# A change to a kernel

A Trainium2 kernel in raw Bass. Each change is traced through the code before it is run; then its result is given, and at the end why.

## The inputs

From the reference program:

~~~python
D_MODEL = 1024
BATCH = 1
SEQ = 256
DEPTH = 2
GRID_W = 64
CTX_LEN = 256
N_MOD = 9
D_FF = 2816
EPS = 1e-6
ROPE_BASE = 10000.0
RET_WIDTH = D_MODEL // 2
RET_HEADS = 4
RET_HEAD_DIM = RET_WIDTH // RET_HEADS
RET_CHUNK = 128
S5_WIDTH = D_MODEL - RET_WIDTH
S5_GROUP = 16
S5_GROUPS = S5_WIDTH // S5_GROUP
S5_STATE = 64
S5_DT_MIN = 0.001
S5_DT_MAX = 0.1
AB_IN_WIDTH = 4 * RET_WIDTH + S5_WIDTH
NA_HEADS = 16
NA_HEAD_DIM = D_MODEL // NA_HEADS
NA_KH_MAX = 8
NA_KW = 16
NA_QBLOCK_W = 16
NA_KSPAN_W = 2 * NA_KW
NEG_INF = -1e30
kernel_name = "hybrid_retention_s5_natten_macaron_dit"
~~~

The reference program's inputs, by name, type and shape:

~~~text
x: float32 [1, 256, 1024]
c: float32 [1, 1024]
ctx: float32 [1, 256, 1024]
c_ctx: float32 [1024]
w_mod: float32 [2, 1024, 9216]
b_mod: float32 [2, 9216]
norm_g: float32 [2, 3, 1024]
ffn_w1: float32 [2, 2, 1024, 5632]
ffn_w2: float32 [2, 2, 2816, 1024]
w_in_ab: float32 [1, 1024, 2560]
w_out_ab: float32 [1, 1024, 1024]
ret_decay_logit: float32 [1, 2, 4]
s5_lam_re: float32 [1, 2, 32, 64]
s5_lam_im: float32 [1, 2, 32, 64]
s5_log_dt: float32 [1, 2, 32]
s5_b_re: float32 [1, 2, 32, 64, 16]
s5_b_im: float32 [1, 2, 32, 64, 16]
s5_c_re: float32 [1, 2, 32, 16, 64]
s5_c_im: float32 [1, 2, 32, 16, 64]
s5_d: float32 [1, 512]
s5_glu_w: float32 [1, 512, 512]
s5_glu_b: float32 [1, 512]
na_w_qkv: float32 [1, 1024, 3072]
na_w_o: float32 [1, 1024, 1024]
na_rpb: float32 [1, 16, 15, 31]
final_g: float32 [1024]
~~~

## The kernel

This version passes the check below. Parts that the changes do not touch are left out, as marked.

~~~python
from contextlib import ExitStack
import numpy as np
import concourse.bass as bass
from concourse import mybir
F32 = mybir.dt.float32
F32R = mybir.dt.float32r
ALU = mybir.AluOpType
ACT = mybir.ActivationFunctionType
AX = mybir.AxisListType
P = 128
D = 1024
KT = D // P
NCTX = 256
NLAT = 256
T = NCTX + NLAT
HALVES = ((0, 0, NCTX), (1, NCTX, T))
FF = 2816
BLOCKS = (12, 10)
N_MOD = 9
# ... lines 20 to 24 left out
CHUNKS = N_MOD * KT
UNITS_MOD = CHUNKS
FIRST_UNITS = KT
# ... lines 28 to 35 left out
BASE, SIZE, ORDER = {}, {}, []
_n = 0
for _name, _count in SEGMENTS:
    BASE[_name], SIZE[_name] = _n, _count
# ... lines 40 to 42 left out
MOD_BESIDE = {"ffn0.up0": (8, 2, 1, 5), "ffn0.down0": (18, 1, 0, 4), "ffn0.up1": (22, 2, 0, 5),
# ... lines 44 to 47 left out
for _name in ORDER:
    if _name in MOD_BESIDE:
        MOD_LOADS[_name] = tuple(_at)
        for _slot in range(MOD_BESIDE[_name][1]):
# ... lines 52 to 58 stand in the diff
KSCALE = float(P) ** -0.5
STATE = ("lre", "lim", "ldt", "k", "r", "t", "dt", "a", "u", "sin", "shalf", "em1", "rad", "cm1", "cos", "nre",
         "wre", "wim", "x0", "x1", "x2", "l0r", "l0i", "l1r", "l1i", "l2r", "l2i", "l3r", "l3i", "l4r", "l4i")
C_IDENT, C_SWAP, C_COS, C_SIN, C_STEP, C_WINDOW = 0, 128, 256, 512, 768, 896
C_END = 960
# ... lines 64 to 90 left out
def weight_tiles(x):
# ... lines 92 to 94 left out
    for f in range(4):
# ... lines 96 to 98 left out
        down = x["ffn_w2"][f // 2, f % 2]
        put(f"ffn{f}.down0", column_tiles(down[:BLOCKS[0] * P], P))
        put(f"ffn{f}.down1", column_tiles(down[BLOCKS[0] * P:], P))
    w_in = column_tiles(x["w_in_ab"][0], 256)
# ... lines 103 to 107 left out
    for n, segment in enumerate(("na_q", "na_k", "na_v")):
# ... lines 109 to 111 left out
def laid_out(x):
    out = {"tiles": weight_tiles(x)}
    out["h"] = np.concatenate([x["ctx"][0], x["x"][0]]).T.reshape(KT, P, T).transpose(1, 0, 2)
    cond = np.stack([x["c_ctx"], x["c"][0]])
# ... lines 116 to 125 stand in the diff
    out["s5_rows"] = np.stack([by_state(a) for a in (x["s5_lam_re"][0], x["s5_lam_im"][0], dt)], 1).reshape(P, 96)
    skip = np.zeros((32, 16, 32), np.float32)
    skip[np.arange(32), :, np.arange(32)] = x["s5_d"][0].reshape(16, 32).T
    out["s5_skip"] = skip.reshape(32, 512)
    b = np.stack([x["s5_b_re"][0], x["s5_b_im"][0]]).reshape(2, 2, 16, 2, 64, 16)
    out["s5_b"] = b.transpose(3, 4, 0, 2, 1, 5).reshape(P, 1024)
# ... lines 132 to 139 left out
def program(nc, i, out):
    with ExitStack() as ctx:
        def sem(name):
            return ctx.enter_context(nc.semaphore(name))
        def sbuf(name, shape, dt=F32, scope=ctx):
            return scope.enter_context(nc.sbuf_tensor(name, shape, dt))
        const = sbuf("const", [P, C_END])
        ones = sbuf("ones", [P, P])
        eps = sbuf("eps", [P, 1])
        mean_c = sbuf("mean_c", [P, 1])
        warm = sbuf("warm", [P, 1])
        std = sbuf("std", [P, 4])
        total = sbuf("total", [P, 4])
        rstd = sbuf("rstd", [P, 4])
        h = sbuf("h", [P, KT, T])
        a_hi = sbuf("a_hi", [P, KT, T], F32R)
        a_lo = sbuf("a_lo", [P, KT, T], F32R)
        w_raw = sbuf("w_raw", [P, 2, 2048])
        w_hi = sbuf("w_hi", [P, 2, 2048], F32R)
        w_lo = sbuf("w_lo", [P, 2, 2048], F32R)
        columns = sbuf("columns", [P, COLUMNS])
        bias_mod, gains, glu_b = columns[:, C_BIAS:C_GAIN], columns[:, C_GAIN:C_GLU], columns[:, C_GLU:C_COND]
        cond = sbuf("cond", [P, 2, D])
        half_pi = sbuf("half_pi", [P, 1])
        magic = sbuf("magic", [P, 1])
        cond_k = sbuf("cond_k", [P, KT, 2])
        modv = sbuf("modv", [P, 2 * CHUNKS, 2])
        mod_acc = sbuf("mod_acc", [P, 2, 2, 2])
        gain = sbuf("gain", [P, 2, KT])
        sq = sbuf("sq", [P, 2, T])
        sq_acc = sbuf("sq_acc", [P, T])
        stat = sbuf("stat", [P, 2 * 2 * 2 * (P + 1)])
        scaled = sbuf("scaled", [P, 2, T])
        normed = sbuf("normed", [P, 2, T])
        gate = sbuf("gate", [P, 2, KT])
# ... lines 175 to 181 stand in the diff
            g_lo = sbuf("g_lo", [P, BLOCKS[0], T], F32R, ffn)
            sil = sbuf("sil", [P, 2, T], F32, ffn)
            gated = sbuf("gated", [P, 2, T], F32, ffn)
            with ExitStack() as mod:
# ... lines 186 to 195 stand in the diff
            us = sbuf("us", [P, 16, P], F32, even)
            qk = sbuf("qk", [P, 8, T], F32, even)
            vtok = sbuf("vtok", [P, 4, 512], F32, even)
# ... lines 199 to 230 left out
        with ExitStack() as na:
            q_t = sbuf("q_t", [P, KT, NLAT], F32, na)
            k_t = sbuf("k_t", [P, KT, T], F32, na)
            v_tok = sbuf("v_tok", [P, 4, D], F32, na)
            prob_t = sbuf("prob_t", [P, 4, T], F32, na)
            diag = sbuf("diag", [P, 4, P], F32, na)
            negmax = sbuf("negmax", [P, UNITS], F32, na)
# ... lines 238 to 244 stand in the diff
        hi_ready, lo_ready = sem("hi_ready"), sem("lo_ready")
# ... lines 246 to 254 stand in the diff
        total_ready, std_ready = sem("total_ready"), sem("std_ready")
        rstd_ready, rstd_spread = sem("rstd_ready"), sem("rstd_spread")
        scaled_ready, a_hi_ready = sem("scaled_ready"), sem("a_hi_ready")
        a_ready, gain_ready = sem("a_ready"), sem("gain_ready")
        g_hi_ready, normed_lat = sem("g_hi_ready"), sem("normed_lat")
        dve_chain = sem("dve_chain")
        final_ready = sem("final_ready")
        s5_sem = {n: sem("s5_" + n) for n in (
# ... lines 263 to 272 left out
        NORM_OF = (0, 2, 3, 5)
        FFN_T0 = (0, 0, 0, NCTX)
        NORM_T0 = (0, 0, 0, 0, 0, NCTX, NCTX)
        AFTER_NORM = ("ffn0.up0", "s5_in", "ffn1.up0", "ffn2.up0", "na_k", "ffn3.up0")
# ... lines 277 to 293 left out
            return 0 if norm == 0 else (KT - 1 if "down" in last_h_tile(norm) else KT - 2)
        def last_h_tile(norm):
            return {1: "ffn0.down1", 2: "ab_out", 3: "ffn1.down1", 4: "ffn2.down1", 5: "na_out", 6: "ffn3.down1"}[norm]
# ... lines 297 to 310 left out
        def early(value, n):
            return isinstance(value, int) and value < n
        def mod_at(segment, it, slot):
            first, per, begin, count = MOD_BESIDE.get(segment, (0, 0, 0, 0))
# ... lines 315 to 325 left out
        def c_products(engine, b, to, x):
            qd = slice(4 * b, 4 * b + 4)
            for n, (p, z) in enumerate(x):
                c = c_in[:, p, qd, :].rearrange("p c (a k) -> p c a k", a=1).broadcast_to([P, 4, 4, 16])
                l = pows[:, z, qd, :].rearrange("p c (n a) -> p c n a", a=1).broadcast_to([P, 4, 4, 16])
                ins = engine.tensor_tensor(to[n].rearrange("p (c n k) -> p c n k", c=4, n=4), c, l, ALU.mult)
            return ins
        def c_combine(engine, b, ri, of, op):
            for g in range(2):
                at = slice(64 * g, 64 * g + 64)
                ins = engine.tensor_tensor(cp[at, b % 2, :, ri, 1:9, 16 * g:16 * g + 16],
# ... lines 337 to 358 left out
                             ).then_inc(na_sem["bias"], 16)
        @block.sync
        def _(sp):
            def fetch_mod(segment, it, slot):
# ... lines 363 to 365 left out
                per, begin = MOD_BESIDE[segment][1:3]
                sp.wait_ge(mod_ready, u if per == 1 or early(it, begin + 1) else u - 1)
                src = i["w_mod"][bass.ds(u, 1)].rearrange("a p c -> (a p) c")
                sp.dma_start(mod_raw[:, slot].rearrange("p a c -> p (a c)"), src).then_inc(mod_in[slot], 16)
            def fetch_weights(n, size, slot):
                if not early(n, 2):
                    sp.wait_ge(lo_ready, n - 1)
                src = i["tiles"][bass.ds(n, 1), :, 0:size].rearrange("a p c -> (a p) c")
                sp.dma_start(w_raw[:, slot, 0:size], src).then_inc(w_in[slot], 16)
# ... lines 375 to 406 stand in the diff
                    sp.dma_start(c_in[:].rearrange("p n c k -> p (n c k)"), i["s5_c"]).then_inc(s5_sem["loads"], 16)
                if its > 2:
                    with sp.Fori(1, its - 1) as it:
# ... lines 410 to 412 left out
            for k in range(KT):
                sp.wait_ge(final_ready, k + 1)
                sp.dma_start(out[k], out_t[:, k, :]).then_inc(out_stored, 16)
            sp.wait_ge(out_stored, 16 * KT)
        @block.scalar
        def _(act):
            def split_hi(n, size, slot):
                act.wait_ge(w_in[slot], 8 * (n + 2 - slot))
                if not early(n, 2):
                    act.wait_ge(pe_done, n - 1)
                nc.scalar.activation(w_hi[:, slot, 0:size], w_raw[:, slot, 0:size], ACT.Copy).then_inc(hi_ready, 1)
            def up(segment):
                t0 = FFN_T0[int(segment[3])]
                opens = segment in AFTER_NORM
                def finish(it, slot):
                    act.wait_ge(pe_done, BASE[segment] + 2 * it + slot + 1)
                    nc.scalar.activation(sil[:, slot, t0:T], ps[slot][:, 0, t0:T], ACT.Silu).then_inc(sil_ready, 1)
                    act.wait_ge(ps_free[slot], BASE[segment] // 2 + it + 1)
                    g = g_hi[:, bass.ds(2 * it + slot, 1), t0:T].rearrange("p a t -> p (a t)")
                    nc.scalar.activation(g, gated[:, slot, t0:T], ACT.Copy).then_inc(g_hi_ready, 1)
                def body(it, last):
                    for slot in range(2):
                        nxt = width(segment) if not (last and slot) else width(segment_of(BASE[segment] + SIZE[segment]))
                        split_hi(BASE[segment] + 2 * it + slot + 1, nxt, 1 - slot)
                        finish(it, slot)
                if opens:
# ... lines 439 to 463 stand in the diff
                nxt = segment_of(BASE[segment] + SIZE[segment])
                k_norm = NORM_BESIDE.get(segment)
                tiles = SIZE[segment]
                def step(t, slot, first=False):
                    if segment == "ab_out" and t == 0:
                        pass
# ... lines 470 to 494 left out
            def norm(k_norm):
                t0 = NORM_T0[k_norm]
                c0 = t0 // P
                nc.scalar.activation(warm[:], eps[:], ACT.Sqrt)
                for k in range(norm_first(k_norm), KT):
                    square(k_norm, k, k % 2)
                act.wait_ge(total_ready, k_norm + 1)
# ... lines 502 to 518 stand in the diff
                        ins = nc.scalar.activation(a_hi[:, k, b:e], scaled[:, k % 2, b:e], ACT.Identity,
                                                   bias=modv[:, col(k_norm, 0) + k, half:half + 1],
                                                   scale=gain[:, half, k:k + 1])
                    ins.then_inc(a_hi_ready, 1)
# ... lines 523 to 530 stand in the diff
                    act.wait_ge(S["act"], 1)
                    nc.scalar.activation(q_("t"), q_("r"), ACT.Tanh, scale=0.5).then_inc(S["tanh"], 1)
                if t == 1:
                    act.wait_ge(S["act"], 2)
                    nc.scalar.activation(q_("t"), q_("a"), ACT.Tanh, scale=0.5).then_inc(S["tanh"], 1)
                    nc.scalar.activation(q_("sin"), q_("u"), ACT.Sin, scale=TWO_PI).then_inc(S["sin"], 1)
                    nc.scalar.activation(q_("shalf"), q_("u"), ACT.Sin, scale=TWO_PI / 2).then_inc(S["sin"], 1)
# ... lines 538 to 543 left out
            def mixer0():
                S, R = s5_sem, ret_sem
# ... lines 546 to 588 left out
                def scan_rates(pair):
                    if pair >= 2:
                        act.wait_ge(S["scan"], pair - 1)
                    for d in range(2):
                        ins = nc.scalar.activation(rates[:, pair % 2, d, :, 1:P],
                                                   ones[:, 1:P].rearrange("p (a j) -> p a j", a=1).broadcast_to([P, 2, P - 1]), ACT.Copy,
                                                   scale=r4[:, 2 * pair + d:2 * pair + d + 1])
                    ins.then_inc(S["rates"], 1)
                def sines(b):
# ... lines 598 to 601 left out
                    nc.scalar.activation(tcos[:, b % 2], tcos[:, b % 2], ACT.Sin, bias=half_pi[:, 0:1],
                                         scale=-TWO_PI).then_inc(S["tables"], 1)
# ... lines 604 to 699 left out
            def mixer1():
# ... lines 701 to 737 left out
                def high(tile):
                    act.wait_ge(N["o"], 4 * tile + 4)
                    nc.scalar.activation(
                        a_hi[:, tile, NCTX:T].rearrange("p (r c) -> p r c", c=GRID_W),
                        bank[tile % 2][:, 0:NLAT].rearrange("p (r c) -> p r c", c=GRID_W)[:, :, ::-1],
                        ACT.Copy).then_inc(N["hi"], 1)
                exps(0)
                exps(1)
                for j in range(PAIRS):
                    copy_turned(j)
                    if j + 2 < PAIRS:
                        exps(j + 2)
                    if j >= 2 and j % 2 == 0:
# ... lines 751 to 767 stand in the diff
            norm(6)
        @block.vector
        def _(dve):
            chain = [0]
            def link(ins):
                chain[0] += 1
                ins.then_inc(dve_chain, 1)
                dve.wait_ge(dve_chain, chain[0])
            def split_lo(n, size, slot):
                dve.wait_ge(hi_ready, n + 1)
# ... lines 778 to 784 stand in the diff
                        between()
                    if n >= 2:
                        dve.wait_ge(mod_summed, done + n - 1)
                    nc.vector.scalar_tensor_tensor(junk[:, v], raw[:, c], 1.0, cond[:, v], ALU.mult, ALU.mult,
                                                   accum_out=mod_acc[:, acc, c, v:v + 1]).then_inc(mod_summed, 1)
                dve.wait_ge(mod_summed, done + 4)
                at = bass.ds(2 * u, 2)
                nc.vector.tensor_tensor(modv[:, at, :], mod_acc[:, acc],
                                        bias_mod[:, at].rearrange("p (m a) -> p m a", a=1).broadcast_to([P, 2, 2]),
                                        ALU.add).then_inc(mod_ready, 1)
            def mod_beside(segment, it, slot, between):
# ... lines 796 to 799 left out
                begin = MOD_BESIDE[segment][2]
                dve.wait_ge(mod_in[slot], 16 * (MOD_LOADS[segment][slot] + it + 1 - begin))
                mod_unit(u, mod_raw[:, slot], mod_junk, slot, between)
            def up(segment):
                t0 = FFN_T0[int(segment[3])]
                opens = segment in AFTER_NORM
# ... lines 806 to 809 left out
                def low(j, slot):
                    dve.wait_ge(g_hi_ready, g_base(segment) + j + 1)
                    hi, lo = [x[:, bass.ds(j, 1), t0:T].rearrange("p a t -> p (a t)") for x in (g_hi, g_lo)]
# ... lines 813 to 822 left out
                if opens:
                    split_lo(BASE[segment] + 2, width(segment), 0)
                    gating(0, 0)
                    low(0, 0)
# ... lines 827 to 834 stand in the diff
                low(SIZE[segment] - 1, 1)
            def residual(n, slot, at, pair, t0, gated_by=gate):
                dve.wait_ge(pe_done, n + 1)
                for m in range(pair):
                    for half, b, e in halves(t0):
                        ins = nc.vector.scalar_tensor_tensor(
# ... lines 841 to 844 left out
            def down(segment):
# ... lines 846 to 872 left out
            def norm(k_norm):
                t0 = NORM_T0[k_norm]
                g = (k_norm // 3) * 24 + (k_norm % 3) * KT
                dve.wait_ge(mod_ready, (col(k_norm, 1) + KT) // 2)
                for v in range(2):
# ... lines 878 to 886 stand in the diff
                dve.wait_ge(rstd_spread, k_norm + 1)
                scale(0)
                scale(1)
                for k in range(KT):
                    dve.wait_ge(scaled_ready, KT * k_norm + min(k + 2, KT))
                    if t0 == 0:
                        link(nc.vector.tensor_scalar(normed[:, k % 2, 0:NCTX], scaled[:, k % 2, 0:NCTX], gain[:, 0, k:k + 1],
                                                     modv[:, col(k_norm, 0) + k, 0:1], ALU.mult, ALU.add))
                    dve.wait_ge(normed_lat, KT * k_norm + k + 1)
                    nc.vector.tensor_tensor(a_lo[:, k, t0:T], normed[:, k % 2, t0:T], a_hi[:, k, t0:T].bitcast(F32),
                                            ALU.subtract).then_inc(a_ready, 1)
                    if k < KT - 2:
# ... lines 899 to 908 stand in the diff
            def prepare(tile):
                S = s5_sem
                mul, add, sub = ALU.mult, ALU.add, ALU.subtract
                def tt(o, a, b, op):
                    link(nc.vector.tensor_tensor(q_(o), q_(a), q_(b), op))
# ... lines 914 to 1021 left out
            def mixer0():
                S, R = s5_sem, ret_sem
# ... lines 1024 to 1037 left out
                def build_w(b):
# ... lines 1039 to 1046 left out
                    for n, (x, z) in enumerate(((0, 0), (1, 1), (0, 1), (1, 0))):
                        ins = nc.vector.tensor_tensor(o[n], bs[x], ls[z], mul)
# ... lines 1049 to 1052 left out
                    for ri, op in ((0, sub), (1, add)):
                        for g in range(2):
                            at = slice(64 * g, 64 * g + 64)
                            ins = nc.vector.tensor_tensor(wb[at, :, ri, :, 16 * g:16 * g + 16],
# ... lines 1057 to 1126 left out
                def mask(hd):
# ... lines 1128 to 1134 left out
                    for t in range(2):
                        at = d[:, 0, 384 * t:384 * t + P]
                        ins = nc.vector.tensor_tensor(at, at, const[:, C_IDENT:C_IDENT + P], add)
# ... lines 1138 to 1165 left out
                for m in range(4):
                    ins = nc.vector.tensor_tensor(a_lo[:, 4 + m, :], y[:, m, :], a_hi[:, 4 + m, :].bitcast(F32), sub)
# ... lines 1168 to 1210 left out
            def mixer1():
# ... lines 1212 to 1262 left out
                low(PAIRS // 2 - 1)
                pair_down("na_out", 4, NCTX)
# ... lines 1265 to 1288 stand in the diff
            root_mean(6)
            dve.wait_ge(rstd_spread, 7)
            for k in range(KT):
                nc.vector.scalar_tensor_tensor(out_t[:, k, :], h[:, k, NCTX:T], gains[:, 48 + k:49 + k],
                                               ps_sum[:, NCTX:T], ALU.mult, ALU.mult).then_inc(final_ready, 1)
        @block.gpsimd
        def _(pool):
            def add_squares(k_norm):
                t0 = NORM_T0[k_norm]
                pool.wait_ge(sq_summed, KT * k_norm)
                for k in range(1, KT - 2):
# ... lines 1300 to 1302 left out
                    nc.gpsimd.tensor_tensor(sq_acc[:, t0:T], sq[:, 0, t0:T] if k == 1 else sq_acc[:, t0:T],
                                            sq[:, k % 2, t0:T], ALU.add).then_inc(sq_summed, 2 if k == 1 else 1)
            def mixer0():
# ... lines 1306 to 1310 left out
                pool.wait_ge(pe_done, BASE["s5_in"])
                nc.gpsimd.memset(rates[:, :, :, :, 0:1], 0.0)
# ... lines 1313 to 1318 stand in the diff
                if f == 1:
                    mixer0()
                if f == 3:
                    mixer1()
                if f:
                    add_squares(NORM_OF[f])
            add_squares(6)
        @block.tensor
        def _(pe):
            def turn(dst, src, n=P):
                return pe.transpose(dst, src, const[0:n, C_IDENT:C_IDENT + n])
            def three(dst, w, x, start, stop_, before_lo=None):
                pe.matmul(dst, w[1], x[0], start=start, stop=False)
                pe.matmul(dst, w[0], x[0], start=False, stop=False)
                if before_lo:
                    before_lo()
                return pe.matmul(dst, w[0], x[1], start=False, stop=stop_)
            def up(segment):
                t0 = FFN_T0[int(segment[3])]
                def body(it):
                    for slot in range(2):
                        pe.wait_ge(lo_ready, BASE[segment] + 2 * it + slot + 1)
                        pe.wait_ge(ps_free[slot], BASE[segment] // 2 + it)
                        w = [x[:, slot].rearrange("p (k h f) -> p k h f", k=KT, h=2) for x in (w_hi, w_lo)]
                        for k in range(KT):
                            for m in range(2):
                                mm = three(ps[slot][:, m, t0:T], [x[:, k, m] for x in w],
# ... lines 1346 to 1352 stand in the diff
            def down(segment):
                f, b = int(segment[3]), int(segment[-1])
                t0, K = FFN_T0[f], BLOCKS[b]
                g_end = g_base(segment) + K
                with pe.Fori(0, SIZE[segment] // 2) as it:
                    for slot in range(2):
                        pe.wait_ge(lo_ready, BASE[segment] + 2 * it + slot + 1)
                        pe.wait_ge(ps_free[slot], BASE[segment] // 2 + it)
                        pe.wait_ge(g_split, g_end - 2)
                        w = [x[:, slot, 0:K * P].rearrange("p (k f) -> p k f", k=K) for x in (w_hi, w_lo)]
                        for k in range(K):
                            if k == K - 2:
                                pe.wait_ge(g_split, g_end)
                            mm = three(ps[slot][:, 0, t0:T], [x[:, k] for x in w],
                                       (g_hi[:, k, t0:T], g_lo[:, k, t0:T]), k == 0, k == K - 1)
# ... lines 1368 to 1389 stand in the diff
                    mm = pe.matmul(ps_sum[:, t * P:(t + 1) * P], rstd[:, t:t + 1].broadcast_to([P, P]),
                                   const[:, C_IDENT:C_IDENT + P], start=True, stop=True)
                mm.then_inc(rstd_spread, 1)
            def opening(k_norm):
                segment, t0 = AFTER_NORM[k_norm], FFN_T0[int(AFTER_NORM[k_norm][3])] if "ffn" in AFTER_NORM[k_norm] else 0
# ... lines 1395 to 1397 left out
                for slot, k in order:
# ... lines 1399 to 1405 left out
                    for m in range(2):
                        lo = (lambda: pe.wait_ge(a_ready, KT * k_norm + k + 1)) if slot == 0 and m == 0 else None
# ... lines 1408 to 1411 left out
            def mixer0():
                S, R = s5_sem, ret_sem
# ... lines 1414 to 1642 left out
            def mixer1():
# ... lines 1644 to 1691 left out
                        scores_of(j + 2)
                    if j:
                        outputs_of(j - 1)
# ... lines 1695 to 1717 stand in the diff
                if f == 3:
                    mixer1()
                if f:
                    norm(NORM_OF[f])
                    spread(NORM_OF[f])
# ... lines 1723 to 1742 left out
~~~

## The check

Each version is built for the chip and then run in the instruction-level simulator with its race detector on. The run must end, and the outputs must be finite and agree with the reference within bounds. A version can fail by a data race, a semaphore race, a deadlock, NaN or inf, wrong values, a read of memory that it has not written, or a refusal by the build. The simulator fills memory that was never written with NaN and refuses most reads of bytes that still belong to an earlier tile.

## Change 1, to the kernel above

~~~diff
--- before.py
+++ after.py
@@ -52,7 +52,8 @@
             _at[_slot] += MOD_BESIDE[_name][3]
 BIAS_BESIDE = ("na_q", "na_v")
 C_BIAS, C_GAIN, C_GLU, C_COND = 0, 2 * CHUNKS, 2 * CHUNKS + 56, 2 * CHUNKS + 60
-COLUMNS = 2 * CHUNKS + 76
+C_PICK = C_COND + 2 * KT
+COLUMNS = C_PICK + 2
 MAGIC = 1.5 * 2 ** 23
 LN2_HI, LN2_LO = 0.693359375, -2.12194440e-4
 TWO_PI = float(np.nextafter(np.float32(2 * np.pi), np.float32(0)))
@@ -116,10 +117,12 @@
     out["cond"] = np.repeat(cond.reshape(1, 2 * D), P, 0)
     out["columns"] = np.concatenate(
         [by_partition(x["b_mod"]), by_partition(x["norm_g"]), by_partition(x["final_g"]), by_partition(x["s5_glu_b"]),
-         cond.reshape(2, KT, P).transpose(2, 1, 0).reshape(P, 2 * KT)], 1)
+         cond.reshape(2, KT, P).transpose(2, 1, 0).reshape(P, 2 * KT),
+         (np.arange(P)[:, None] % 32 == np.arange(2)).astype(np.float32)], 1)
     out["w_mod"] = (x["w_mod"].transpose(0, 2, 1).reshape(UNITS_MOD, 2, P, D).transpose(0, 2, 1, 3)
                     .reshape(UNITS_MOD, P, 2 * D))
-    out["w_scale"] = x["w_mod"][0][:, D:2 * D].reshape(KT, P, D).transpose(1, 0, 2)
+    out["w_start"] = (x["w_mod"][0][:, 0:2 * D].reshape(KT, P, 2, KT, P).transpose(3, 1, 0, 2, 4)
+                      .reshape(KT, P, KT, 2 * P))
     def by_state(a):
         return a.reshape(2, 16, 2, 64).transpose(2, 3, 1, 0).reshape(P, 32)
     dt = np.repeat(x["s5_log_dt"][0][:, :, None], 64, 2)
@@ -175,7 +178,7 @@
         ps_all = ctx.enter_context(nc.psum_tensor("ps_all", [P, 4, 512], F32))
         ps = [ps_all[:, 2 * n:2 * n + 2] for n in range(2)]
         bank = [ctx.enter_context(nc.psum_tensor(f"bank{n}", [P, 512], F32)) for n in range(4)]
-        ps_mod, ps_sum = bank[2], bank[3]
+        ps_sum = bank[3]
         glu_to = [[ps[0][:, 0, :], ps[0][:, 1, :]], [bank[2][:], bank[0][:]]]
         with ExitStack() as ffn:
             g_hi = sbuf("g_hi", [P, BLOCKS[0], T], F32R, ffn)
@@ -186,10 +189,9 @@
                 mod_raw = sbuf("mod_raw", [P, 2, 2, D], F32, mod)
                 mod_junk = sbuf("mod_junk", [P, 2, D], mybir.dt.bfloat16, mod)
         with ExitStack() as start:
-            start_raw = sbuf("start_raw", [P, FIRST_UNITS // 2, 2, D], F32, start)
-            start_scale = sbuf("start_scale", [P, KT, D], F32, start)
-            start_junk = sbuf("start_junk", [P, 2, D], mybir.dt.bfloat16, start)
-            start_row = sbuf("start_row", [2, D], F32, start)
+            start_w = sbuf("start_w", [P, KT, KT, 2 * P], F32, start)
+            start_row = sbuf("start_row", [P, 2, 2 * P], F32, start)
+            cond_pad = sbuf("cond_pad", [P, KT, 32], F32, start)
         with ExitStack() as end:
             out_t = sbuf("out_t", [P, KT, NLAT], F32, end)
         with ExitStack() as even:
@@ -238,7 +240,7 @@
             rowsum = sbuf("rowsum", [P, UNITS], F32, na)
             recip = sbuf("recip", [P, UNITS], F32, na)
             bias = sbuf("bias", [P, NH, 6, GRID_W], F32, na)
-        const_in, columns_in, h_in, cond_in = sem("const_in"), sem("columns_in"), sem("h_in"), sem("cond_in")
+        const_in, ident_in, columns_in, cond_in = sem("const_in"), sem("ident_in"), sem("columns_in"), sem("cond_in")
         set_done = sem("set_done")
         cond_ready = sem("cond_ready")
         w_in = [sem("w_in0"), sem("w_in1")]
@@ -246,9 +248,11 @@
         pe_done = sem("pe_done")
         ps_free = [sem("ps_free0"), sem("ps_free1")]
         mod_in = [sem("mod_in0"), sem("mod_in1")]
-        start_in = [sem(f"start_in{n}") for n in range(FIRST_UNITS // 2)]
-        scale_in = [sem(f"scale_in{n}") for n in range(4)]
+        h_in = [sem(f"h_in{n}") for n in range(KT // 2)]
+        start_in = [sem(f"start_in{n}") for n in range(KT)]
+        start_even, start_hi, start_lo = sem("start_even"), sem("start_hi"), sem("start_lo")
         start_product, start_copied, start_turned = sem("start_product"), sem("start_copied"), sem("start_turned")
+        start_gain = sem("start_gain")
         mod_summed, mod_ready = sem("mod_summed"), sem("mod_ready")
         sil_ready, g_split = sem("sil_ready"), sem("g_split")
         sq_ready, sq_summed = sem("sq_ready"), sem("sq_summed")
@@ -375,32 +379,36 @@
             def body(segment, it, last):
                 for slot in range(2):
                     n = BASE[segment] + 2 * it + slot
-                    if not (last and slot):
+                    if early(n, 1):
+                        pass
+                    elif not (last and slot):
                         fetch_weights(n + 1, width(segment), 1 - slot)
                     elif segment_of(BASE[segment] + SIZE[segment]):
                         fetch_weights(n + 1, width(segment_of(BASE[segment] + SIZE[segment])), 0)
                     fetch_mod(segment, it, slot)
-            def fetch_start(n):
-                sp.dma_start(start_raw[:, n].rearrange("p a c -> p (a c)"), i["w_mod"][n]).then_inc(start_in[n], 16)
-            def fetch_scale(n):
-                sp.dma_start(start_scale[:, 2 * n:2 * n + 2], i["w_scale"][:, 2 * n:2 * n + 2]).then_inc(scale_in[n], 16)
+            def fetch_start(m):
+                sp.dma_start(start_w[:, m].rearrange("p k c -> p (k c)"), i["w_start"][m].rearrange("p k c -> p (k c)")
+                             ).then_inc(start_in[m], 16)
             sp.dma_start(columns[:], i["columns"]).then_inc(columns_in, 16)
+            fetch_start(0)
+            for n in range(KT // 2):
+                sp.dma_start(h[:, 2 * n:2 * n + 2, :].rearrange("p k t -> p (k t)"),
+                             i["h"][:, 2 * n:2 * n + 2, :].rearrange("p k t -> p (k t)")).then_inc(h_in[n], 16)
+            sp.dma_start(const[:, C_IDENT:C_IDENT + P], i["const"][:, C_IDENT:C_IDENT + P]).then_inc(ident_in, 16)
+            fetch_weights(0, 2048, 0)
+            fetch_start(1)
+            fetch_start(2)
+            fetch_weights(1, 2048, 1)
+            for m in range(3, KT):
+                fetch_start(m)
+            sp.dma_start(const[:, P:C_END], i["const"][:, P:C_END]).then_inc(const_in, 16)
             sp.dma_start(cond[:].rearrange("p v c -> p (v c)"), i["cond"]).then_inc(cond_in, 16)
-            fetch_start(0)
-            fetch_scale(0)
-            sp.dma_start(const[:], i["const"]).then_inc(const_in, 16)
-            fetch_start(1)
-            sp.dma_start(h[:].rearrange("p k t -> p (k t)"), i["h"].rearrange("p k t -> p (k t)")).then_inc(h_in, 16)
-            fetch_scale(1)
-            fetch_start(2)
-            fetch_scale(2)
-            fetch_start(3)
-            fetch_scale(3)
-            fetch_weights(0, 2048, 0)
             for segment in ORDER:
                 mixer_loads(sp, segment)
                 its = SIZE[segment] // 2
                 body(segment, 0, its == 1)
+                if segment == "ffn0.up0":
+                    sp.wait_ge(mod_ready, FIRST_UNITS)
                 if segment == "ffn0.down1":
                     sp.wait_ge(mod_ready, 32)
                     sp.dma_start(b_raw[:].rearrange("p n c k -> p (n c k)"), i["s5_b"]).then_inc(s5_sem["loads"], 16)
@@ -439,25 +447,21 @@
                     split_hi(BASE[segment] + 2, width(segment), 0)
                     finish(0, 0)
                     finish(0, 1)
-                    if segment == "ffn1.up0":
-                        act.wait_ge(cond_in, 32)
+                    if segment in ("ffn0.up0", "ffn1.up0"):
+                        act.wait_ge(cond_in, 16 if segment == "ffn0.up0" else 32)
                         nc.scalar.activation(cond[:], cond[:], ACT.Silu).then_inc(cond_ready, 1)
                 with act.Fori(1 if opens else 0, SIZE[segment] // 2 - 1) as it:
                     body(it, False)
                 body(SIZE[segment] // 2 - 1, True)
             def square(k_norm, k, slot):
                 t0 = NORM_T0[k_norm]
-                if k_norm:
-                    per = 1 if "down" in last_h_tile(k_norm) else 2
-                    if per == 1:
-                        n = (BASE[last_h_tile(k_norm)] + k - slot) // 2
-                    else:
-                        n = (BASE[last_h_tile(k_norm)] + k // 2) // 2
-                    act.wait_ge(ps_free[slot if per == 1 else (k // 2) % 2], n + 1)
+                per = 1 if "down" in last_h_tile(k_norm) else 2
+                if per == 1:
+                    n = (BASE[last_h_tile(k_norm)] + k - slot) // 2
                 else:
-                    act.wait_ge(h_in, 16)
-                if not early(KT * k_norm + k, 2):
-                    act.wait_ge(sq_summed, KT * k_norm + k - 1)
+                    n = (BASE[last_h_tile(k_norm)] + k // 2) // 2
+                act.wait_ge(ps_free[slot if per == 1 else (k // 2) % 2], n + 1)
+                act.wait_ge(sq_summed, KT * k_norm + k - 1)
                 nc.scalar.activation(sq[:, slot, t0:T], h[:, bass.ds(k, 1), t0:T].rearrange("p a t -> p (a t)"),
                                      ACT.Square).then_inc(sq_ready, 1)
             def down(segment):
@@ -502,17 +506,8 @@
                 nc.scalar.activation(std[:, c0:], total[:, c0:], ACT.Sqrt, bias=eps[:, 0:1]).then_inc(std_ready, 1)
                 if k_norm == 6:
                     return
-                n = BASE[AFTER_NORM[k_norm]] + 1
-                if k_norm == 0:
-                    act.wait_ge(start_product, 1)
-                    for m in range(2):
-                        ins = nc.scalar.activation(start_row[:, 512 * m:512 * m + 512], bank[m][0:2, :], ACT.Copy)
-                    ins.then_inc(start_copied, 1)
-                    act.wait_ge(w_in[0], 16)
-                    nc.scalar.activation(w_hi[:, 0, :], w_raw[:, 0, :], ACT.Copy).then_inc(hi_ready, 1)
-                else:
-                    split_hi(n, 2048, 1)
-                act.wait_ge(gain_ready, k_norm + 1)
+                split_hi(BASE[AFTER_NORM[k_norm]] + 1, 2048, 1)
+                act.wait_ge(gain_ready, k_norm)
                 for k in range(KT):
                     act.wait_ge(scaled_ready, KT * k_norm + k + 1)
                     for half, b, e in halves(t0):
@@ -523,8 +518,42 @@
                     nc.scalar.activation(normed[:, k % 2, NCTX:T], scaled[:, k % 2, NCTX:T], ACT.Identity,
                                          bias=modv[:, col(k_norm, 0) + k, 1:2],
                                          scale=gain[:, 1, k:k + 1]).then_inc(normed_lat, 1)
-                    if k_norm == 0 and k == 1:
-                        split_hi(n, 2048, 1)
+            def begin():
+                def start_rows(m):
+                    act.wait_ge(start_product, m + 1)
+                    if m >= 2:
+                        act.wait_ge(start_turned, m - 1)
+                    nc.scalar.activation(start_row[:, m % 2, :], bank[m % 2][:, 0:2 * P], ACT.Copy).then_inc(start_copied, 1)
+                act.wait_ge(columns_in, 16)
+                act.wait_ge(set_done, 6)
+                nc.scalar.activation(cond_pad[:, :, 0:2], columns[:, C_COND:C_PICK].rearrange("p (k v) -> p k v", v=2),
+                                     ACT.Silu).then_inc(cond_ready, 1)
+                nc.scalar.activation(warm[:], eps[:], ACT.Sqrt)
+                for n in range(KT // 2):
+                    act.wait_ge(h_in[n], 16)
+                    if n >= 2:
+                        act.wait_ge(sq_ready, 2 * n - 2)
+                    nc.scalar.activation(scaled[:, n % 2, :], h[:, 2 * n, :], ACT.Square).then_inc(start_even, 1)
+                    if n == 1:
+                        start_rows(0)
+                act.wait_ge(w_in[0], 16)
+                nc.scalar.activation(w_hi[:, 0, 0:1024], w_raw[:, 0, 0:1024], ACT.Copy).then_inc(start_hi, 1)
+                act.wait_ge(total_ready, 1)
+                nc.scalar.activation(std[:], total[:], ACT.Sqrt, bias=eps[:, 0:1]).then_inc(std_ready, 1)
+                nc.scalar.activation(w_hi[:, 0, 1024:2048], w_raw[:, 0, 1024:2048], ACT.Copy).then_inc(hi_ready, 1)
+                for k in range(KT):
+                    act.wait_ge(scaled_ready, k + 1)
+                    act.wait_ge(start_gain, k + 1)
+                    for half, b, e in HALVES:
+                        ins = nc.scalar.activation(a_hi[:, k, b:e], scaled[:, k % 2, b:e], ACT.Identity,
+                                                   bias=modv[:, k, half:half + 1], scale=gain[:, half, k:k + 1])
+                    ins.then_inc(a_hi_ready, 1)
+                    if k < KT - 1:
+                        start_rows(k + 1)
+                    nc.scalar.activation(normed[:, k % 2, NCTX:T], scaled[:, k % 2, NCTX:T], ACT.Identity,
+                                         bias=modv[:, k, 1:2], scale=gain[:, 1, k:k + 1]).then_inc(normed_lat, 1)
+                    if k == 2:
+                        split_hi(1, 2048, 1)
             def prepare(t):
                 S = s5_sem
                 if t == 0:
@@ -751,17 +780,14 @@
                         high(j // 2 - 1)
                 high(PAIRS // 2 - 1)
                 down("na_out")
-            act.wait_ge(columns_in, 16)
-            nc.scalar.activation(cond_k[:].rearrange("p k v -> p (k v)"), columns[:, C_COND:COLUMNS], ACT.Silu).then_inc(cond_ready, 1)
-            act.wait_ge(cond_in, 16)
-            nc.scalar.activation(cond[:], cond[:], ACT.Silu).then_inc(cond_ready, 1)
-            act.wait_ge(set_done, 5)
+            begin()
             for f in range(4):
                 if f == 1:
                     mixer0()
                 if f == 3:
                     mixer1()
-                norm(NORM_OF[f])
+                if f:
+                    norm(NORM_OF[f])
                 for b in range(2):
                     up(f"ffn{f}.up{b}")
                     down(f"ffn{f}.down{b}")
@@ -778,7 +804,7 @@
                 nc.vector.tensor_tensor(w_lo[:, slot, 0:size], w_raw[:, slot, 0:size],
                                         w_hi[:, slot, 0:size].bitcast(F32), ALU.subtract).then_inc(lo_ready, 1)
             def mod_unit(u, raw, junk, acc, between=None):
-                done = 4 * u if early(u, FIRST_UNITS // 2) else 4 * (u - FIRST_UNITS // 2)
+                done = 4 * (u - FIRST_UNITS)
                 for n in range(4):
                     c, v = n // 2, n % 2
                     if between and n == 2:
@@ -827,8 +853,8 @@
                     gating(0, 1)
                 else:
                     body(0, False)
-                if segment == "ffn1.up0":
-                    dve.wait_ge(cond_ready, 3)
+                if segment in ("ffn0.up0", "ffn1.up0"):
+                    dve.wait_ge(cond_ready, 2 if segment == "ffn0.up0" else 3)
                 with dve.Fori(1, SIZE[segment] // 2 - 1) as it:
                     body(it, False)
                 body(SIZE[segment] // 2 - 1, True)
@@ -878,9 +904,8 @@
                     ins = nc.vector.scalar_tensor_tensor(gain[:, v, :], modv[:, col(k_norm, 1):col(k_norm, 1) + KT, v], 1.0,
                                                          gains[:, g:g + KT], ALU.add, ALU.mult)
                 ins.then_inc(gain_ready, 1)
-                dve.wait_ge(gain_ready, k_norm + 1)
-                if k_norm:
-                    root_mean(k_norm)
+                dve.wait_ge(gain_ready, k_norm)
+                root_mean(k_norm)
                 def scale(k):
                     nc.vector.tensor_tensor(scaled[:, k % 2, t0:T], h[:, k, t0:T], ps_sum[:, t0:T],
                                             ALU.mult).then_inc(scaled_ready, 1)
@@ -899,10 +924,51 @@
                         scale(k + 2)
                     if k == 1:
                         split_lo(BASE[AFTER_NORM[k_norm]] + 1, 2048, 1)
+            def begin():
+                def scale(k):
+                    nc.vector.tensor_tensor(scaled[:, k % 2, :], h[:, k, :], ps_sum[:], ALU.mult).then_inc(scaled_ready, 1)
+                for n in range(KT // 2):
+                    dve.wait_ge(h_in[n], 16)
+                    link(nc.vector.tensor_tensor(normed[:, n % 2, :], h[:, 2 * n + 1, :], h[:, 2 * n + 1, :], ALU.mult))
+                    dve.wait_ge(start_even, n + 1)
+                    if n >= 2:
+                        dve.wait_ge(sq_summed, 2 * n - 2)
+                    nc.vector.tensor_tensor(sq[:, n % 2, :], scaled[:, n % 2, :], normed[:, n % 2, :], ALU.add).then_inc(sq_ready, 2)
+                root_mean(0)
+                dve.wait_ge(start_hi, 1)
+                nc.vector.tensor_tensor(w_lo[:, 0, 0:1024], w_raw[:, 0, 0:1024], w_hi[:, 0, 0:1024].bitcast(F32),
+                                        ALU.subtract).then_inc(start_lo, 1)
+                dve.wait_ge(rstd_spread, 1)
+                scale(0)
+                scale(1)
+                dve.wait_ge(columns_in, 16)
+                for k in range(KT):
+                    dve.wait_ge(start_turned, k + 1)
+                    nc.vector.tensor_tensor(modv[:, k:k + KT + 1:KT, :], bank[k % 2][:, 2 * P:2 * P + 4].rearrange("p (s v) -> p s v", v=2),
+                                            bias_mod[:, k:k + KT + 1:KT].rearrange("p (s a) -> p s a", a=1).broadcast_to([P, 2, 2]),
+                                            ALU.add).then_inc(mod_ready, 1)
+                    dve.wait_ge(mod_ready, k + 1)
+                    nc.vector.tensor_scalar(gain[:, :, k], modv[:, KT + k, :], 1.0, gains[:, k:k + 1],
+                                            ALU.add, ALU.mult).then_inc(start_gain, 1)
+                    dve.wait_ge(start_gain, k + 1)
+                    dve.wait_ge(scaled_ready, min(k + 2, KT))
+                    link(nc.vector.tensor_scalar(normed[:, k % 2, 0:NCTX], scaled[:, k % 2, 0:NCTX], gain[:, 0, k:k + 1],
+                                                 modv[:, k, 0:1], ALU.mult, ALU.add))
+                    dve.wait_ge(normed_lat, k + 1)
+                    nc.vector.tensor_tensor(a_lo[:, k, :], normed[:, k % 2, :], a_hi[:, k, :].bitcast(F32),
+                                            ALU.subtract).then_inc(a_ready, 1)
+                    if k < KT - 2:
+                        scale(k + 2)
+                    if k == 0:
+                        dve.wait_ge(hi_ready, 1)
+                        nc.vector.tensor_tensor(w_lo[:, 0, 1024:2048], w_raw[:, 0, 1024:2048], w_hi[:, 0, 1024:2048].bitcast(F32),
+                                                ALU.subtract).then_inc(lo_ready, 1)
+                    if k == 2:
+                        split_lo(1, 2048, 1)
             def root_mean(k_norm):
                 t0 = NORM_T0[k_norm]
                 dve.wait_ge(sq_summed, KT * (k_norm + 1))
-                parts = ps_sum[:, 0:4 * (3 if k_norm else KT)].rearrange("p (n t) -> p t n", t=4)
+                parts = ps_sum[:, 0:4 * (3 if k_norm else KT // 2)].rearrange("p (n t) -> p t n", t=4)
                 nc.vector.tensor_reduce(total[:, t0 // P:], parts[:, t0 // P:], AX.X, ALU.add).then_inc(total_ready, 1)
                 dve.wait_ge(std_ready, k_norm + 1)
                 nc.vector.reciprocal(rstd[:, t0 // P:], std[:, t0 // P:]).then_inc(rstd_ready, 1)
@@ -1265,24 +1331,14 @@
             nc.vector.memset(ones[:], 1.0).then_inc(set_done, 1)
             nc.vector.memset(mean_c[:], 1.0 / D).then_inc(set_done, 1)
             nc.vector.memset(eps[:], EPS).then_inc(set_done, 1)
-            dve.wait_ge(columns_in, 16)
-            dve.wait_ge(cond_ready, 2)
-            for u in range(FIRST_UNITS // 2):
-                dve.wait_ge(start_in[u], 16)
-                mod_unit(u, start_raw[:, u], start_junk, u % 2)
-                if u == 2:
-                    root_mean(0)
-            dve.wait_ge(start_turned, 1)
-            nc.vector.tensor_tensor(modv[:, KT:2 * KT, :], ps_mod[:, 0:2 * KT].rearrange("p (m v) -> p m v", v=2),
-                                    bias_mod[:, KT:2 * KT].rearrange("p (m a) -> p m a", a=1).broadcast_to([P, KT, 2]),
-                                    ALU.add).then_inc(mod_ready, FIRST_UNITS // 2)
-            split_lo(0, 2048, 0)
+            begin()
             for f in range(4):
                 if f == 1:
                     mixer0()
                 if f == 3:
                     mixer1()
-                norm(NORM_OF[f])
+                if f:
+                    norm(NORM_OF[f])
                 for b in range(2):
                     up(f"ffn{f}.up{b}")
                     down(f"ffn{f}.down{b}")
@@ -1313,6 +1369,7 @@
                 nc.gpsimd.memset(wb[:].rearrange("p a b c d -> p (a b c d)"), 0.0).then_inc(S["pads"], 1)
             def mixer1():
                 add_squares(4)
+            nc.gpsimd.memset(cond_pad[:].rearrange("p k c -> p (k c)"), 0.0).then_inc(set_done, 1)
             nc.gpsimd.memset(half_pi[:], float(np.pi / 2)).then_inc(set_done, 1)
             nc.gpsimd.memset(magic[:], MAGIC).then_inc(set_done, 1)
             for f in range(4):
@@ -1346,7 +1403,7 @@
                                            (a_hi[:, k, t0:T], a_lo[:, k, t0:T]), k == 0, k == KT - 1)
                         mm.then_inc(pe_done, 1)
                 opens = segment in AFTER_NORM
-                if opens:
+                if opens and AFTER_NORM.index(segment):
                     opening(AFTER_NORM.index(segment))
                 with pe.Fori(1 if opens else 0, SIZE[segment] // 2) as it:
                     body(it)
@@ -1368,22 +1425,70 @@
                         mm.then_inc(pe_done, 1)
             def norm(k_norm):
                 t0 = NORM_T0[k_norm]
-                blocks = range(t0 // P, T // P)
-                def sums(src, n):
-                    for t in blocks:
-                        mm = pe.matmul(ps_sum[:, 4 * n + t:4 * n + t + 1], src[:, t * P:(t + 1) * P], mean_c[:],
-                                       start=True, stop=True)
-                    return mm
-                if k_norm == 0:
+                pe.wait_ge(sq_summed, KT * k_norm + KT - 2)
+                sums(sq_acc, 0, t0)
+                for k in (KT - 2, KT - 1):
+                    pe.wait_ge(sq_ready, KT * k_norm + k + 1)
+                    sums(sq[:, k % 2], k - KT + 3, t0).then_inc(sq_summed, 1)
+            def sums(src, n, t0):
+                for t in range(t0 // P, T // P):
+                    mm = pe.matmul(ps_sum[:, 4 * n + t:4 * n + t + 1], src[:, t * P:(t + 1) * P], mean_c[:],
+                                   start=True, stop=True)
+                return mm
+            def begin():
+                def start_products(m):
+                    pe.wait_ge(start_in[m], 16)
+                    if m >= 2:
+                        pe.wait_ge(start_copied, m - 1)
+                        pe.wait_ge(mod_ready, m - 1)
                     for k in range(KT):
-                        pe.wait_ge(sq_ready, k + 1)
-                        sums(sq[:, k % 2], k).then_inc(sq_summed, 1)
-                else:
-                    pe.wait_ge(sq_summed, KT * k_norm + KT - 2)
-                    sums(sq_acc, 0)
-                    for k in (KT - 2, KT - 1):
-                        pe.wait_ge(sq_ready, KT * k_norm + k + 1)
-                        sums(sq[:, k % 2], k - KT + 3).then_inc(sq_summed, 1)
+                        q = k % 4
+                        mm = pe.matmul(bank[m % 2][32 * q:32 * q + 32, 0:2 * P], cond_pad[:, k, :], start_w[:, m, k, :],
+                                       start=(k < 4), stop=(k >= 4))
+                    mm.then_inc(start_product, 1)
+                def start_turn(m):
+                    pe.wait_ge(start_copied, m + 1)
+                    for s in range(2):
+                        mm = pe.matmul(bank[m % 2][:, 2 * P + 2 * s:2 * P + 2 * s + 2], start_row[:, m % 2, s * P:(s + 1) * P],
+                                       columns[:, C_PICK:C_PICK + 2], start=True, stop=True)
+                    mm.then_inc(start_turned, 1)
+                def first_products(slot, k):
+                    if slot == 0:
+                        if k == 0:
+                            pe.wait_ge(start_lo, 1)
+                        if k == 4:
+                            pe.wait_ge(lo_ready, 1)
+                        pe.wait_ge(a_hi_ready, k + 1)
+                    elif k == 0:
+                        pe.wait_ge(lo_ready, 2)
+                    w = [x[:, slot].rearrange("p (k h f) -> p k h f", k=KT, h=2) for x in (w_hi, w_lo)]
+                    for m in range(2):
+                        lo = (lambda: pe.wait_ge(a_ready, k + 1)) if slot == 0 and m == 0 else None
+                        mm = three(ps[slot][:, m, :], [x[:, k, m] for x in w], (a_hi[:, k, :], a_lo[:, k, :]),
+                                   k == 0, k == KT - 1, lo)
+                    if k == KT - 1:
+                        mm.then_inc(pe_done, 1)
+                pe.wait_ge(set_done, 6)
+                pe.wait_ge(cond_ready, 1)
+                start_products(0)
+                for n in range(KT // 2):
+                    pe.wait_ge(sq_ready, 2 * n + 2)
+                    sums(sq[:, n % 2], n, 0).then_inc(sq_summed, 2)
+                start_turn(0)
+                pe.wait_ge(ident_in, 16)
+                spread(0)
+                start_products(1)
+                for k in range(KT):
+                    first_products(0, k)
+                    if k < KT - 1:
+                        start_turn(k + 1)
+                    if 2 <= k < KT - 1:
+                        first_products(1, k - 2)
+                    if k < KT - 2:
+                        start_products(k + 2)
+                for k in range(5, KT):
+                    first_products(1, k)
+                pe.wait_ge(const_in, 16)
             def spread(k_norm):
                 pe.wait_ge(rstd_ready, k_norm + 1)
                 for t in range(NORM_T0[k_norm] // P, T // P):
@@ -1695,23 +1800,7 @@
                 outputs_of(PAIRS - 1)
                 for j in range(4):
                     pair_tile("na_out", j, 8, 0, lambda k: pe.wait_ge(N["mix"], k + 1) if j == 0 else None, NCTX)
-            pe.wait_ge(set_done, 5)
-            pe.wait_ge(cond_ready, 1)
-            for k in range(KT):
-                if k % 2 == 0:
-                    pe.wait_ge(scale_in[k // 2], 16)
-                for n in range(2):
-                    mm = pe.matmul(bank[n][0:2, :], cond_k[:, k, :], start_scale[:, k, 512 * n:512 * n + 512],
-                                   start=(k == 0), stop=(k == KT - 1))
-                if k == 3:
-                    norm(0)
-            mm.then_inc(start_product, 1)
-            pe.wait_ge(const_in, 16)
-            pe.wait_ge(start_copied, 1)
-            for m in range(KT):
-                mm = turn(ps_mod[:, 2 * m:2 * m + 2], start_row[:, m * P:(m + 1) * P], 2)
-            mm.then_inc(start_turned, 1)
-            spread(0)
+            begin()
             for f in range(4):
                 if f == 1:
                     mixer0()
~~~

### Trace

1. The hunks, in order.
- `C_PICK`, `COLUMNS` grow by two columns, and `columns` gains a 0/1 pick matrix. `w_scale` is replaced by `w_start`.
- `ps_mod` goes. `start_w`, `start_row` and `cond_pad` replace the old start buffers.
- Semaphores: `ident_in`, four `h_in`, eight `start_in`, `start_even`, `start_hi`, `start_lo`, `start_gain`.
- SP: new load order, weights 0 and 1 prefetched, and a wait of `mod_ready` for 8.
- ACT: `begin()`, cond Silu moved into ffn0.up0, `gain_ready` counts lowered by one, norm-0 branches gone.
- DVE: `begin()`, `done = 4 * (u - FIRST_UNITS)`, `root_mean` with KT // 2 parts.
- Pool: `cond_pad` memset. PE: `begin()`, with `opening(0)` skipped.

2. Data layout. `w_mod[0][:, 0:2D]` reshaped (k, p, s, m, c) and transposed (3,1,0,2,4) gives (m, p, k, s, c). So `start_w[:, m, k, :]` holds shift block m, then scale block m, for input rows k. `C_COND:C_PICK` is 16 columns in (k, v) order, as `cond.reshape(2, KT, P).transpose(2, 1, 0)` lays them. COLUMNS is 2*CHUNKS+78, and 76+2 columns follow 2*CHUNKS. These agree.

3. Do the four column tiles sum properly? Product k goes to partitions 32q, q = k % 4, with start for k<4 and stop for k>=4. Could a later `start=True` wipe another group? The Trainium skill's PSUM page gives the zero region as the bank × the quadrants written, and each group has its own quadrant. Rows 0 and 1 of each quadrant carry v; rows 2 to 31 are zero by the padding. The pick column selects p % 32 == v, so the turn sums four partial sums into [128, 2] per s. That is the complete 8-term sum. Output starts 0/32/64/96 with 32 columns are legal column tiles.

4. Who initialises `cond_pad`? Pool's memset is a third Pool increment of `set_done`; with DVE's three that makes 6. ACT waits 6 before writing `[:, :, 0:2]`, and PE waits `set_done` 6 and `cond_ready` 1. PE reads `columns` with no direct wait, but `cond_ready` 1 follows ACT's `columns_in` wait.

5. Squares. For n=0 and 1 ACT writes `scaled[n%2]`, DVE writes `normed[n%2]`, linked, then adds into `sq[n%2]` and gives `sq_ready` 2 and 4. At n=2 ACT waits `sq_ready` 2 (add 0 done), and DVE waits `sq_summed` 2 (PE sums 0 done). At n=3 both values are 4. The end is 8 and 8, the base norm 1 expects. Does DVE overwrite `normed[0]` at n=2 before add 0 has read it? Both are on VectorE, a strict FIFO, with a linked multiply of n=1 between. PE fills ps_sum columns 0 to 15; `4 * (KT // 2)` reads exactly 16. Each column sums two k's, so the mean is complete.

6. PE, ACT and DVE before the k loop. PE issues products(0), sums 0..3, turn(0). ACT's `start_rows(0)` sits after n=1 and needs only product 1, issued before the sums. After n=3 ACT makes the first weight half, then std after `total_ready`. DVE is in `root_mean(0)`, which needs `sq_summed` 8, already due. `spread(0)` needs `rstd_ready` 1 and `ident_in`. No cycle here.

7. k=0. PE has issued products(1) before `first_products(0, 0)`. DVE: `start_turned` 1, modv, `mod_ready` 1, `start_gain` 1. ACT: a_hi, `start_rows(1)` on product 2, then `normed_lat` 1. DVE gives `a_ready` 1. PE does turn(1) on copied 2, and products(2) after copied 1 and `mod_ready` 1: bank 0's products were copied and its turned columns read.

8. k=2. `first_products(0, 2)` needs a_hi 3. ACT's `start_rows(3)` needs product 4, issued by PE at k=1, and `start_turned` 2, so start_row slot 1 is free. Then `split_hi(1)` gives `hi_ready` 2 and DVE `split_lo(1)` gives `lo_ready` 2. PE's turn(3) precedes `first_products(1, 0)`, which waits for that 2. Nothing DVE needs at k=2 stands behind this wait. products(4) then needs copied 3 and `mod_ready` 3.

9. Last trips. At k=5 products(7) is issued. At k=6: turn(7), then `first_products(1, 4)`. At k=7 ACT skips `start_rows`, and PE ends slot 0 with `pe_done` 1. Slot 1 steps 5 to 7 follow, giving `pe_done` 2. All eight k occur for each slot.

10. Bank sharing. ACT reads bank[m%2] between product and turn; DVE reads it after the turn; PE returns after `mod_ready`. Different m parity means different banks. ps_sum is read by DVE only after the spread. `ps[0]` is read by ACT after `pe_done` 1 while PE writes ps[1]'s banks. Closed.

11. Weight halves. `(k h f)` puts k 0..3 in columns 0..1023. PE waits `start_lo` 1 for k=0 and `lo_ready` 1 at k=4. SP reloads slot 0 with n=2 after `lo_ready` 1, by which time both subtractions and ACT's copies are complete. `early(n, 1)` skips only n=0, whose successor was prefetched; `w_in[1]` 16 matches 8*(1+2-1).

12. Aliasing. Start takes 64+2+1 = 67 KiB against 72 before. Placed over the freed ffn space, g_hi, g_lo, sil and gated cover 56 KiB and mod_raw 56 to 72 KiB, so mod_raw lies on start_w m=7, start_row and cond_pad. Does a fetch land early? `sp.wait_ge(mod_ready, FIRST_UNITS)` requires all eight modv additions, hence every product and turn. Sil, gated and g_hi writes follow `pe_done` 1, after products(7) in PE order.

13. modv and gain. `k:k+KT+1:KT` is {k, k+8}. Bias slices match. `gain[:, :, k]` = (scale+1)*gains[k], guarded by the `mod_ready` wait, and ACT waits `start_gain`. `scaled` slot reuse waits `normed_lat` k+1, which follows a_hi on ACT. The addition takes one PSUM and one SBUF input, which is legal.

14. Counts after the start. `mod_ready` ends at 8 as before. `mod_summed` starts at 0 for u=8, since `done` = 0. `gain_ready` is first incremented in norm 1 and waited there as 1. `cond_ready`: 1, then 2 in ffn0.up0, then 3; DVE waits 2 before its first mod unit because begin is 1. `ident_in` covers the identity and `const_in` the rest; PE sees both before mixers. What orders other engines' reads of `const` in the mixers is not traced here, and most of those reads are in left-out lines.

15. Weighing. No fault follows from the printed lines. The riskiest new access is the mod_raw load over start_w, start_row and cond_pad, closed by `sp.wait_ge(mod_ready, FIRST_UNITS)`. Residual risk lies in the column-tiled fp32 products and in left-out waits. The forecast is a pass.

Verdict before the run: it passes the check (chance of passing: 86 in 100).

### Result

The version passed the check. It also gave the right result on a Trainium2 chip.

## Why change 1 passed

A near version failed with a data race:

~~~text
RaceCondition: Single-core race (core 0)
WRITE(mod_raw) without proper synchronization with prior op READ(start_w) which is PE instruction #151, but this WRITE is only synchronized with PE instructions through #144. The current op is SDMA packets on HWDGE queue of SP (qSPDynamicHW) engines 0,1,2,3,4,5,6,7,8,9,10,11,12,13,14,15 (#20 on engine 0).
Prior Instruction I-6837 :  PE Matmult wait:S[mod_ready]>=6 out=[dt.float32@bank1_set:[[512, 32], [1, 256]]] in=[dt.float32@start_w_set+14336:[[16384, 128], [1, 256]], dt.float32@cond_pad_set:[[256, 128], [1, 32]]] start_tensor_calc=True stop_tensor_calc=False tile_size=(128, 32) tile_position=(0, 0) 
[cut]
~~~

From that version to this one:

~~~diff
--- before.py
+++ after.py
@@ -408,4 +408,6 @@
                 its = SIZE[segment] // 2
                 body(segment, 0, its == 1)
+                if segment == "ffn0.up0":
+                    sp.wait_ge(mod_ready, FIRST_UNITS)
                 if segment == "ffn0.down1":
                     sp.wait_ge(mod_ready, 32)
~~~

It could most easily have broken where `mod_raw` reuses the bytes of `start_w`. By the declared shapes, `g_hi`, `g_lo`, `sil` and `gated` fill 56 KiB and `mod_raw` the next 16 KiB. The 64 KiB `start_w` therefore has its block 7 under `mod_raw`, followed by `start_row` and `cond_pad`.

`fetch_mod` runs first inside the `Fori`, where `early(it, begin + 1)` is false. With `per` 2 and first unit 8 it waits `u - 1`, which is 7 (the line forming `u` is left out). `mod_ready` 7 proves turn(6). PE issues turn(6) at k = 5 ahead of `start_products(7)`, which waits only for 6, so block 7 may still be read.

The near version's message names that pair: `WRITE(mod_raw)` against PE's read at `start_w_set+14336`, which is 7 × 2048 elements, under `wait:S[mod_ready]>=6`.

The added `sp.wait_ge(mod_ready, FIRST_UNITS)` asks for 8. That needs turn(7), issued at k = 6 after the last products, so all reads of `start_w`, `start_row` and `cond_pad` are finished. The code decides the case: the semaphore value waited for must prove the last reader, not an earlier PE instruction.

The trace in hindsight. The forecast was right. Step 12 decided it. It places `mod_raw` at 56 to 72 KiB over `start_w` block 7, `start_row` and `cond_pad`, and closes it with `sp.wait_ge(mod_ready, FIRST_UNITS)`. The near version's message confirms that overlap. Step 12 does not show that the fetch's own wait reaches only 7, which is why the added line is needed; step 9 supplies the order that makes 8 sufficient. One sentence of step 10 is false: DVE does not read `ps_sum` only after the spread, since `root_mean(0)` reduces its first 16 columns before it. That read is safe, because it waits for `sq_summed` 8 and `spread(0)` waits for `rstd_ready` 1, which follows it. The other steps stand.

The pass settles, for the simulator and the chip run, step 15's doubt about the column-tiled fp32 products. It also settles the order of the reads of `const` in left-out mixer lines, which step 14 left open. Nothing rests on a guess.

To carry over. When a startup buffer shares bytes with a later prefetch buffer, find the last instruction that reads the overlapping part and check that the value the load waits for can be reached only after that read. A count one short may prove only an instruction issued ahead of it.
